# A change to a kernel

A Trainium2 kernel in Tile. Each change is traced through the code before it is run; then its result is given, and at the end why.

## The inputs

From the reference program:

~~~python
D_MODEL = 2048
BATCH = 1
SEQ = 256
DEPTH = 1
N_META = 16
N_HEADS = 16
HEAD_DIM = 128
D_ATTN = N_HEADS * HEAD_DIM
KV_RANK = 256
IDX_HEADS = 8
IDX_DIM = 64
TOPK_MAX = 256
POOL_WINDOWS = (2, 4, 8, 16)
N_POOL_GROUPS = 4
D_POOL = D_MODEL // 2
POOL_GROUP = D_POOL // N_POOL_GROUPS
D_FF = 4 * D_MODEL
Q_BLOCK = 128
EPS = 1e-6
SPLIT_SIZES = (D_ATTN, KV_RANK, IDX_HEADS * IDX_DIM, IDX_DIM, IDX_HEADS, D_POOL, D_MODEL, D_MODEL)
N_IN = sum(SPLIT_SIZES)
kernel_name = "hybrid_dsa_multiscale_pool_gated"
_drawn_inputs = setup_inputs
def setup_inputs(seed: int = 0) -> dict:
    key = jax.random.key(seed)
    ks = jax.random.split(key, 17)
    f32 = jnp.float32
    def nrm(k, shape, fan_in):
        return jax.random.normal(k, shape, f32) * (fan_in ** -0.5)
    def gain(k, shape):
        return 1.0 + 0.02 * jax.random.normal(k, shape, f32)
    return {
        "x": jax.random.normal(ks[0], (BATCH, SEQ, D_MODEL), f32),
        "meta_tokens": jax.random.normal(ks[1], (N_META, D_MODEL), f32),
        "norm_mix_g": gain(ks[2], (DEPTH, D_MODEL)),
        "w_in": nrm(ks[3], (DEPTH, D_MODEL, N_IN), D_MODEL),
        "kv_norm_g": gain(ks[4], (DEPTH, KV_RANK)),
        "idx_k_norm_g": gain(ks[5], (DEPTH, IDX_DIM)),
        "w_uk": nrm(ks[6], (DEPTH, N_HEADS, KV_RANK, HEAD_DIM), KV_RANK),
        "w_uv": nrm(ks[7], (DEPTH, N_HEADS, KV_RANK, HEAD_DIM), KV_RANK),
        "w_attn_o": nrm(ks[8], (DEPTH, D_ATTN, D_MODEL), D_ATTN),
        "w_pool": nrm(ks[9], (DEPTH, N_POOL_GROUPS, POOL_GROUP, POOL_GROUP), POOL_GROUP),
        "pool_scale": gain(ks[10], (DEPTH, D_POOL)),
        "w_pool_o": nrm(ks[11], (DEPTH, D_POOL, D_MODEL), D_POOL),
        "w_out": nrm(ks[12], (DEPTH, D_MODEL, D_MODEL), D_MODEL),
        "norm_mlp_g": gain(ks[13], (DEPTH, D_MODEL)),
        "w_mlp_in": nrm(ks[14], (DEPTH, D_MODEL, D_FF), D_MODEL),
        "w_mlp_out": nrm(ks[15], (DEPTH, D_FF, D_MODEL), D_FF),
        "final_norm_g": gain(ks[16], (D_MODEL,)),
    }
def setup_inputs(seed=0):
    import zlib
    import numpy as np
    out = dict(_drawn_inputs(seed))
    spreads = {}
    factors = {'norm_mix_g': 3.267,
     'kv_norm_g': 8.0,
     'idx_k_norm_g': 4.654,
     'pool_scale': 18.448,
     'norm_mlp_g': 10.769,
     'final_norm_g': 8.441}
    for name, (base, spread) in spreads.items():
        noise = np.random.default_rng([zlib.crc32(name.encode()), seed]).standard_normal(out[name].shape)
        drawn = base * np.exp(spread * noise) if base else spread * noise
        out[name] = __import__('jax').numpy.asarray(drawn.astype(out[name].dtype))
    for name, factor in factors.items():
        out[name] = (out[name] * factor).astype(out[name].dtype)
    return out
~~~

## The kernel

This version passes the check below. Parts that the changes do not touch are left out, as marked.

~~~python
# ... lines 1 to 4 stand in the diff
from concourse.masks import make_identity
from concourse._compat import with_exitstack
F32 = mybir.dt.float32
F32R = mybir.dt.float32r
AF = mybir.ActivationFunctionType
ALU = mybir.AluOpType
AX = mybir.AxisListType
PSUM = bass.MemoryType.PSUM
P = 128
D = 2048
KC = D // P
S = 256
NM = 16
L = S + NM
# ... lines 19 to 22 left out
IDIM = 64
TOPK = L // 4
# ... lines 25 to 27 left out
EPS = 1e-6
WIN = (2, 4, 8, 16)
C_Q = 0
C_KV = D
C_QI = C_KV + R
C_KI = C_QI + IH * IDIM
C_P = C_KI + IDIM + IH
C_GA = C_P + NG * GRP
C_GB = C_GA + D
N0 = NM + P
N1 = L
SC = N0 + N1
NEG = -1.5e38
REPL = -3.0e38
BIG = 3.0e38
NSLOT = 40
NPLAIN = 18
RAW_BUFS = 3
# ... lines 46 to 54 stand in the diff
        self.low = min(self.low, len(self.free))
        return t
    def put(self, t):
        self.free.append(t)
def flat(slot):
    return slot.rearrange("p a b -> p (a b)")
@with_exitstack
def decoder_layer(ctx, tc, x, meta, g_mix, w_in, kv_g, ik_g, w_uk, w_uv, w_ao, w_pool,
                  pool_scale, w_po, w_out, g_mlp, w1, w2, g_fin, out):
    nc = tc.nc
    x, out, w_in, w_ao, w_po, w_out, w1, w2 = x[0], out[0], w_in[0], w_ao[0], w_po[0], w_out[0], w1[0], w2[0]
    w_uk, w_uv, w_pool = w_uk[0], w_uv[0], w_pool[0]
    act = ctx.enter_context(tc.tile_pool(name="act", bufs=1))
# ... lines 68 to 81 stand in the diff
    def mbank():
        return pm.tile([P, 512], F32, tag="m", name="m")
    def split_psum(dst, ps, n, rows=P):
        A.copy(dst[:rows, 0, :n], ps)
        V.tensor_tensor(out=dst[:rows, 1, :n], in0=ps, in1=dst.bitcast(F32)[:rows, 0, :n], op=ALU.subtract)
    def split_sbuf(dst, src, n):
        A.copy(dst[:, 0, :n], src)
        V.tensor_tensor(out=dst[:, 1, :n], in0=src, in1=dst.bitcast(F32)[:, 0, :n], op=ALU.subtract)
    def split_scaled(dst, ps, n, col):
        A.activation(dst[:, 0, :n], ps, AF.Copy, scale=col)
        V.scalar_tensor_tensor(out=dst[:, 1, :n], in0=ps, scalar=col, in1=dst.bitcast(F32)[:, 0, :n],
                               op0=ALU.mult, op1=ALU.subtract)
    def split_stages(dst, src, n):
        return [lambda: A.copy(dst[:, 0, :n], src),
                lambda: V.tensor_tensor(out=dst[:, 1, :n], in0=src, in1=dst.bitcast(F32)[:, 0, :n],
                                        op=ALU.subtract)]
    def pair(ps, dst=None):
        b = evp.tile([P, S], F32, tag="b", bufs=3, name="b")
        t = evp.tile([P, S], F32, tag="t", bufs=5, name="t") if dst is None else dst
        return t, [lambda: A.copy(b, ps[:, 1]),
                   lambda: V.tensor_tensor(out=t, in0=ps[:, 0], in1=b, op=ALU.add)]
    def split_pair(dst, ps):
        t, st = pair(ps)
        return st + split_stages(dst, t, S)
    def wave(jobs):
        for w in range(max(len(st) + j for j, st in enumerate(jobs))):
            for j, st in enumerate(jobs):
                if 0 <= w - j < len(st):
                    st[w - j]()
    def mm3(ps, wh, wl, xh, xl, first, last):
        T.matmul(ps, wh, xh, start=first, stop=False)
# ... lines 113 to 120 stand in the diff
    ms = [plain.get() for _ in range(4)]
    def load_x(dst, s):
        for t in range(2):
# ... lines 124 to 132 stand in the diff
    G.dma_start(out=grow2[16:24, :], in_=gain_rows(pool_scale))
    G.dma_start(out=grow2[24:26, :], in_=gain_rows(kv_g))
    G.dma_start(out=grow2[26:27, 0:IDIM], in_=ik_g)
    G.dma_start(out=grow2[26:27, IDIM:P], in_=ik_g)
    gcol = cst.tile([P, 43], F32, name="gcol")
    units = deque()
    loading = [None]
    blocks = []
    class Block:
# ... lines 142 to 147 stand in the diff
            blocks.append(Block(u, src, shape, mm, pops))
        return blocks[-len(halves)]
    def load_unit(part=None):
        if units:
            if not part:
                u = units.popleft()
                u["raw"] = wraw.tile([P, 2048], F32, tag="raw", name="raw")
                loading[0] = u
            u = loading[0]
            if part is None:
                u["load"](u["raw"])
            else:
                u["load"](u["raw"], (2 * part, 2 * part + 2))
    def convert(i):
        if i >= len(blocks):
# ... lines 163 to 168 left out
    def split_block(b, i):
# ... lines 170 to 178 left out
        else:
            hi = wsp.tile([P, 1024], F32R, tag="hi", name="hi")
            lo = wsp.tile([P, 1024], F32R, tag="lo", name="lo")
            hv = hi[:, 0:a * n].rearrange("p (a n) -> p a n", a=a)
            lv = lo[:, 0:a * n].rearrange("p (a n) -> p a n", a=a)
            if i == 0:
                for kk in range(a):
                    A.copy(hv[:, kk], src[:, kk])
                    V.tensor_tensor(out=lv[:, kk], in0=src[:, kk], in1=hv.bitcast(F32)[:, kk], op=ALU.subtract)
                b.hi, b.lo = hv, lv
                return
            A.copy(hv, src)
            if POOL_FROM <= i < POOL_TO and a == 2:
                for e, kk in ((G, 1), (V, 0)):
                    e.tensor_tensor(out=lv[:, kk], in0=src[:, kk], in1=hv.bitcast(F32)[:, kk], op=ALU.subtract)
# ... lines 194 to 199 stand in the diff
    pools = deque()
    gates = deque()
    pool_a, pool_b = [], []
    def pop_side():
        if pool_b:
            pool_b.pop()()
        if pool_a:
            pool_b.append(pool_a.pop()())
        if side:
            if side[0][1] is None or side[0][1]():
                side.popleft()[0]()
        elif pools:
            pool_a.append(pool_tile(pools.popleft()))
        elif gates and not pool_b:
            sigmoid(gates.popleft())
    def w_unit(w, k0, c0, ncol, mm, last=False):
        def load(raw, ks=(0, 4)):
            a, b = ks
            nc.sync.dma_start(out=raw[:, a * ncol:b * ncol].rearrange("p (k n) -> p k n", n=ncol),
                              in_=w[(k0 + a) * P:(k0 + b) * P, c0:c0 + ncol].rearrange("(k p) n -> p k n", p=P))
# ... lines 220 to 226 stand in the diff
            def go(hi, lo):
                if k == 0:
                    st["ps"] = [gbank() for _ in range(tiles)]
                wides = [wide is not None and wide[j] for j in range(tiles)]
                pss = [st["ps"][j][:, 0:L] if wides[j] else st["ps"][j].rearrange("p (a n) -> p a n", a=2)
                       for j in range(tiles)]
                todo = [(j, kk) for j in range(tiles) for kk in range(2)]
                if k == 0 and lead:
                    todo.sort(key=lambda jk: jk[1])
                for j, kk in todo:
                    ps = pss[j]
                    xt, o = rhs(k + kk)
                    wh, wl = hi[:, kk, j * P:(j + 1) * P], lo[:, kk, j * P:(j + 1) * P]
                    f, l = k + kk == 0, k + kk == nk - 1
                    if wides[j]:
                        mm3(ps, wh, wl, xt[:, 0, :], xt[:, 1, :], f, l)
                    else:
# ... lines 244 to 250 stand in the diff
            b = w_unit(w, 4 * u, c0, ncol, mm, u == nk // 4 - 1)
            first = first or b
        return first
    def slab_n(w, k_base, c0, lhs, nk, done):
        st = {}
        def mm(k):
            kb = k - k_base
            def go(hi, lo):
                if kb == 0:
                    st["ps"] = [gbank() for _ in range(2)]
                for t in range(2):
                    ps = st["ps"][t]
                    for kk in range(2):
                        xh, xl = lhs(kb + kk, t)
                        f, l = kb + kk == 0, kb + kk == nk - 1
                        T.matmul(ps, xh, hi[:, kk], start=f, stop=False)
                        T.matmul(ps, xh, lo[:, kk], start=False, stop=False)
                        T.matmul(ps, xl, hi[:, kk], start=False, stop=l)
                if kb + 2 == nk:
                    wave([done(t, st["ps"][t]) for t in range(2)])
            return go
        first = None
        for u in range(nk // 4):
            b = w_unit(w, k_base + 4 * u, c0, 512, mm, u == nk // 4 - 1)
            first = first or b
        return first
    def slab_last(w, k_base, c0, lhs, nk, done):
        kept = []
        def half_mm(ps, t, i, c=slice(0, 512)):
            hi, lo = ([w[:, c] for w in part] for part in kept[i])
            for kk in range(2):
                xh, xl = lhs(2 * i + kk, t)
# ... lines 283 to 286 left out
        ps = []
        def mm(k):
            i = (k - k_base) // 2
            def go(hi, lo):
                if i == 0:
                    ps.extend(gbank() for _ in range(3))
                kept.append((hi, lo) if isinstance(hi, list) else ([hi[:, 0], hi[:, 1]], [lo[:, 0], lo[:, 1]]))
                half_mm(ps[0], 0, i)
                if i == nk // 2 - 1:
                    done(0, [ps[0][:, 0:256], ps[0][:, 256:512]])
                    for h in range(2):
                        for n in range(nk // 2):
                            half_mm(ps[1 + h][:, 0:256], 1, n, slice(256 * h, 256 * h + 256))
                    done(1, [ps[1][:, 0:256], ps[2][:, 0:256]])
# ... lines 301 to 321 left out
    def push_kv_norm():
        env = {}
# ... lines 324 to 346 left out
        def s4():
            kvf = kvraw["t"]
            for cc in range(2):
                t = slots.get()
                split_sbuf(t, kvf[:, cc, :], L)
                ckv.append(t)
            for k in ("sq", "r"):
                plain.put(env[k])
            plain.put(kvraw["t"])
        for f in (s0, s1, s2, s2b, s2c, s3, s4):
            push(f)
    def done_a2(j, ps):
        if j < 2:
            t = slots.get()
            qi.append(t)
            return split_pair(t, ps)
# ... lines 363 to 369 stand in the diff
        def s1():
            raw = kw["raw"]
            ps = mbank()
            for t in range(2):
                T.transpose(ps[:, t * P:(t + 1) * P], raw[:, 0, NM + t * P:NM + (t + 1) * P], ident)
            for t in range(2):
                A.activation(wn[t], ps[:, t * P + IDIM:t * P + IDIM + IH], AF.Copy, scale=r_w[:, t:t + 1])
            V.tensor_tensor(out=raw[0:IDIM, 1, :], in0=raw[0:IDIM, 0, :], in1=rbc[0:IDIM], op=ALU.mult)
        def s1b():
            env["sq"] = plain.get()
            A.activation(env["sq"][0:IDIM, 0, :], kw["raw"][0:IDIM, 1, :], AF.Square)
        def s2():
            raw = kw["raw"]
            ps = mbank()
            T.matmul(ps[:, 0:L], ones[0:IDIM, :], env["sq"][0:IDIM, 0, :], start=True, stop=True)
# ... lines 385 to 407 left out
        def score(h):
            def go():
                rl = flat(env["rl"][h % 2])
                b = (h % 2) * IDIM
                q, k = qi[h // 2], kw["k"]
                ps = mbank()
                for t, c0, n in ((0, 0, N0), (1, N0, N1)):
                    qh = q[b:b + IDIM, 0, t * P:(t + 1) * P]
                    ql = q[b:b + IDIM, 1, t * P:(t + 1) * P]
                    mm3(ps[:, c0:c0 + n], qh, ql, k[b:b + IDIM, 0, 0:n], k[b:b + IDIM, 1, 0:n], True, True)
                for t, c0, n in ((0, 0, N0), (1, N0, N1)):
                    A.activation(rl[:, c0:c0 + n], ps[:, c0:c0 + n], AF.Relu, scale=r_i[:, t:t + 1])
                if h > 0:
                    acc(h - 1)
            return go
        def acc(h):
# ... lines 424 to 444 left out
        def rnd(r):
            last = (r + 1) * 8 > TOPK
            def go():
                work = flat(env["work"])
                for t in range(2):
                    w0, n = SEC[t]
                    V.max(env["m8"][t], work[:, w0:w0 + n])
                    if last:
                        V.memset(env["m8"][t][:, TOPK % 8:8], BIG)
                        n += 8 - TOPK % 8
                    V.match_replace(work[:, w0:w0 + n], env["m8"][t], work[:, w0:w0 + n], REPL)
# ... lines 456 to 477 left out
    def kv_block(m):
        def load(raw):
            for kind, w in ((0, w_uk), (1, w_uv)):
                nc.sync.dma_start(out=raw[:, kind * 512:(kind + 1) * 512].rearrange("p (a e) -> p a e", e=DH),
                                  in_=w[2 * m:2 * m + 2].rearrange("h (c p) e -> p (h c) e", p=P))
        def go(hi, lo):
            hi = hi.rearrange("p k (h c e) -> p k h c e", h=2, c=2)
            lo = lo.rearrange("p k (h c e) -> p k h c e", h=2, c=2)
# ... lines 486 to 506 left out
        at, pops = KV_AT, 0
# ... lines 508 to 511 left out
    def push_attention():
        env = {}
        def s1(h):
            def go():
# ... lines 516 to 524 left out
                st = stp.tile([P, 8], F32, tag="st", name="st")
# ... lines 526 to 532 left out
        def s1b(h):
            sm, st = env[h]
            f = flat(sm)
            for t, c0, n in ((0, 0, N0), (1, N0, N1)):
                A.activation(f[:, c0:c0 + n], f[:, c0:c0 + n], AF.Exp, bias=st[:, t:t + 1],
                             accum_out=st[:, 2 + t:3 + t])
        def s2(h):
            sm, st = env[h]
# ... lines 541 to 544 left out
        def s3(h):
            def go():
# ... lines 547 to 564 left out
        def s4(h):
            def go():
# ... lines 567 to 585 left out
        def both(f, g):
            def go():
                for h in (f, g):
                    if h is not None:
                        h()
# ... lines 591 to 597 left out
    def done_q(s):
        def go(j, ps):
            t = slots.get()
            def last():
                qT[4 * s + j] = t
            return split_pair(t, ps) + [last]
# ... lines 604 to 612 left out
    def done_ga(s):
        def go(j, ps):
            if j % 2 == 0:
                ga.append(plain.get())
            return scaled_pair(half(ga, 4 * s + j), ps)
# ... lines 618 to 625 left out
    def done_gb(s):
        def go(j, ps):
            if j % 2 == 0:
                bq.append(plain.get())
            b = half(bq, 4 * s + j)
            if s == 3 and j == 3:
                for k in range(KC):
                    slots.put(hT[k])
            if j % 2 == 0:
                return scaled_pair(b, ps)
            return scaled_pair(b, ps) + [lambda t=bq[-1]: gates.append(t)]
# ... lines 637 to 640 left out
    def done_p(s):
        def go(j, ps):
            i = 4 * s + j
            if i % 2 == 0:
                praw.append(plain.get())
            return [scaled(praw[i // 2][:, i % 2, :], ps, L), lambda: pools.append(i)]
        return go
    def pool_tile(i):
        g = i // 2
        p = praw[i // 2][:, i % 2, :]
        tmp = plain.get()
# ... lines 652 to 670 left out
    def pool_blocks():
        def load(raw):
            nc.sync.dma_start(out=raw.rearrange("p (a n) -> p a n", n=GRP),
                              in_=w_pool.rearrange("g (c p) n -> p (g c) n", p=P))
        def mm(hf):
            def go(hi, lo):
                for g in range(2):
                    gg = 2 * hf + g
                    for j in range(2):
                        ps = gbank()[:, 0:S]
                        for c in range(2):
                            y = yT[2 * gg + c]
                            mm3(ps, hi[:, 2 * g + c, j * P:(j + 1) * P], lo[:, 2 * g + c, j * P:(j + 1) * P],
                                y[:, 0, 0:S], y[:, 1, 0:S], c == 0, c == 1)
                        t = slots.get()
                        split_scaled(t, ps, S, gcol[:, 32 + 2 * gg + j:33 + 2 * gg + j])
                        bp.append(t)
                    for c in range(2):
                        slots.put(yT.pop(2 * gg + c))
# ... lines 690 to 692 left out
        add_unit(load, [(src(hf), (4, GRP), mm(hf), 0) for hf in range(2)])
# ... lines 694 to 696 left out
    def done_e(s):
        def go(j, ps):
            b = half(bq, 4 * s + j)
            if s == 3 and j == 3:
                for t in bp:
                    slots.put(t)
            t, st = pair(ps)
            return st + [lambda: V.tensor_tensor(out=b, in0=t, in1=b, op=ALU.mult)]
# ... lines 705 to 708 left out
    def done_d(s):
        def go(j, ps):
            i = 4 * s + j
            g, b = half(ga, i), half(bq, i)
            t = slots.get()
            a, st = pair(ps)
            def last():
                mg.append(t)
                if i % 2:
                    plain.put(ga[i // 2])
                    plain.put(bq[i // 2])
                if i == KC - 1:
                    for h in range(H):
                        slots.put(oT[h])
            return st + [lambda: V.tensor_tensor(out=a, in0=a, in1=g, op=ALU.mult),
                         lambda: V.tensor_tensor(out=a, in0=a, in1=b, op=ALU.add)] + split_stages(t, a, S) + [last]
        return go
    hr = [[None] * 4 for _ in range(2)]
    ss = cst.tile([P, 2, 5], F32, name="ss")
    V.memset(ss, 0.0)
# ... lines 729 to 735 stand in the diff
                G.dma_start(out=flat(hr[t][s])[:, 0:512], in_=x[t * P:(t + 1) * P, s * 512:(s + 1) * 512])
    def lhs_mg(k, t):
        return mg[k][:, 0, t * P:(t + 1) * P], mg[k][:, 1, t * P:(t + 1) * P]
    def square_piece(t, s):
# ... lines 740 to 748 stand in the diff
            def last():
                push(lambda: square_piece(t, s))
                if t == 1:
                    for c in range(4):
                        push(lambda c=c: h2_chunk(4 * s + c))
                    if s == 3:
                        push(norm2_stat)
                        for m in mg:
                            slots.put(m)
            return [lambda: V.tensor_tensor(out=f, in0=ps, in1=f, op=ALU.add), last]
        return go
    def h2_chunk(c):
        s, cc = c // 4, c % 4
        ps = mbank()
        for t in range(2):
            T.transpose(ps[:, t * P:(t + 1) * P], flat(hr[t][s])[:, cc * P:(cc + 1) * P], ident)
# ... lines 765 to 810 stand in the diff
            t = plain.get()
            G.dma_start(out=flat(t)[:, 0:512],
                        in_=g_fin[s * 512:(s + 1) * 512].partition_broadcast(P))
# ... lines 814 to 845 stand in the diff
    for s in range(3):
        slab_t(w_in, C_Q + s * 512, 4, rhs_h, done=done_q(s))
    for s in range(4):
        slab_t(w_in, C_GA + s * 512, 4, rhs_h, done=done_ga(s))
        if s == 1:
            slab_t(w_in, C_Q + 3 * 512, 4, rhs_h, done=done_q(3))
    for s in range(2):
        slab_t(w_in, C_P + s * 512, 4, rhs_h, done=done_p(s), wide=(1, 1, 1, 1))
    for s in range(4):
        slab_t(w_in, C_GB + s * 512, 4, rhs_h, done=done_gb(s))
    for m in range(H // 2):
        kv_block(m)
    pool_blocks()
    for s in range(4):
        b = slab_t(w_po, s * 512, 4, rhs_bp, nk=8, done=done_e(s))
        if s == 0:
            b.pre = close_gates
    for s in range(4):
        slab_t(w_ao, s * 512, 4, rhs_o, done=done_d(s))
    for s in range(4):
        b = slab_n(w_out, 0, s * 512, lhs_mg, KC, done_out(s))
        if s == 0:
            b.pre = reload_x
    for gi in range(4):
        n = len(blocks)
        mlp_group(gi)
        if gi == 3:
            blocks[n].pre = load_gf
    for b in blocks:
        if all(u is not b.unit for u in units):
            units.append(b.unit)
    rcol = cst.tile([P, 3], F32, name="rcol")
# ... lines 878 to 886 stand in the diff
        A.copy(gcol[:, 16:43], ps[:, 0:27])
    def stat(s, t, on_act):
        rows = NM if t == 2 else P
        src = flat(ms[s] if t == 2 else xs[t][s])[0:rows, 0:512]
        j = plain.get()
        if on_act:
            A.activation(flat(j)[0:rows, 0:512], src, AF.Square, accum_out=sm1[0:rows, t, s:s + 1])
        else:
            V.tensor_tensor_reduce(out=flat(j)[0:rows, 0:512], in0=src, in1=src, scale=1.0, scalar=0.0,
                                   op0=ALU.mult, op1=ALU.add, accum_out=sm1[0:rows, t, s:s + 1])
        plain.put(j)
    def norm1_stat():
        V.tensor_reduce(rcol, sm1, axis=AX.X, op=ALU.add)
        V.tensor_scalar(rcol, rcol, 1.0 / D, EPS, op0=ALU.mult, op1=ALU.add)
# ... lines 901 to 910 left out
        for dst, c in ((r_q, DH), (r_i, IDIM), (r_w, IH)):
            V.tensor_scalar_mul(dst, rcol[:, 0:2], c ** -0.5)
    def norm1_rows():
        ps = mbank()
# ... lines 915 to 921 left out
        ps = mbank()
# ... lines 923 to 936 left out
    ps = mbank()
# ... lines 938 to 940 left out
        chunk_in(c)
    convert(0)
    for c in range(2, 4):
        chunk_in(c)
    convert(1)
    order = [(s, t) for s in range(4) for t in (0, 1)] + [(s, 2) for s in range(4)]
    for i in range(0, 12, 2):
        push(lambda i=i: (stat(*order[i], True), stat(*order[i + 1], i >= 8)))
    push(norm1_stat)
    push(gains2)
    push(norm1_recip)
    push(lambda: None)
    push(norm1_rows)
# ... lines 954 to 959 stand in the diff
            convert(i + 3)
        if i > 0:
            for _ in range(b.pops):
                pop_side()
        b.mm(b.hi, b.lo)
        if b.split_late:
            convert(i + 3)
        if i < 6:
            chunk_in(2 * i + 4)
            chunk_in(2 * i + 5)
            convert(i + 2)
_INS = ['x', 'meta_tokens', 'norm_mix_g', 'w_in', 'kv_norm_g', 'idx_k_norm_g', 'w_uk', 'w_uv', 'w_attn_o',
        'w_pool', 'pool_scale', 'w_pool_o', 'w_out', 'norm_mlp_g', 'w_mlp_in', 'w_mlp_out', 'final_norm_g']
_OUTS = [((1, 256, 2048), 'float32')]
def kernel(**inputs):
# ... lines 975 to 980 left out
    arrays, args = {}, []
    for name in _INS:
        a = _np.ascontiguousarray(inputs[name])
        arrays[f"in_{name}_dram"] = a
        args.append(nc.dram_tensor(f"in_{name}_dram", a.shape, _mybir.dt.from_np(a.dtype), kind="ExternalInput").ap())
    for i, (shape, dtype) in enumerate(_OUTS):
        dt = _mybir.dt.from_np(_np.dtype(dtype))
        args.append(nc.dram_tensor(f"out_{i}_dram", shape, dt, kind="ExternalOutput").ap())
# ... lines 989 to 992 left out
~~~

## The check

Each version is built for the chip and then run in the instruction-level simulator with its race detector on. The run must end, and the outputs must be finite and agree with the reference within bounds. A version can fail by a data race, a semaphore race, a deadlock, NaN or inf, wrong values, a read of memory that it has not written, or a refusal by the build. The simulator fills memory that was never written with NaN and refuses most reads of bytes that still belong to an earlier tile. Tile gives a tile its slot at its first write; tiles of one tag take their slots in the order in which the code first writes them, while other ready work may be reordered; a deadlock over slots is found when the kernel is built.

## Change 1, to the kernel above

~~~diff
--- before.py
+++ after.py
@@ -1,4 +1,5 @@
-from collections import deque
+from contextlib import ExitStack
+from collections import defaultdict, deque
 import concourse.bass as bass
 import concourse.tile as tile
 from concourse import mybir
@@ -46,9 +47,12 @@
 KV_AT = 51
 WARM = 9
 POOL_FROM, POOL_TO = 20, 112
+NWORK = 20
+SUMS = (1, 3, 5, 6)
+WALK = ((0, 1, 2, 3, 4, 5, 6, 7), (1, 0, 3, 2, 5, 4, 6, 7))
 class Slots:
-    def __init__(self, pool, n, dtype, name):
-        self.free = deque(pool.tile([P, 2, L], dtype, name=f"{name}{i}") for i in range(n))
+    def __init__(self, pool, n, dtype, name, w=L):
+        self.free = deque(pool.tile([P, 2, w], dtype, name=f"{name}{i}") for i in range(n))
         self.low = n
     def get(self):
         t = self.free.popleft()
@@ -68,14 +72,17 @@
     cst = ctx.enter_context(tc.tile_pool(name="cst", bufs=1))
     wraw = ctx.enter_context(tc.tile_pool(name="wraw", bufs=RAW_BUFS))
     wsp = ctx.enter_context(tc.tile_pool(name="wsp", bufs=4))
-    ptp = ctx.enter_context(tc.tile_pool(name="ptp", bufs=2))
     evp = ctx.enter_context(tc.tile_pool(name="evp", bufs=1))
     stp = ctx.enter_context(tc.tile_pool(name="stp", bufs=4))
+    early = ExitStack()
+    ptp = early.enter_context(tc.tile_pool(name="ptp", bufs=2))
+    fpl = early.enter_context(tc.tile_pool(name="fpl", bufs=1))
+    ecst = early.enter_context(tc.tile_pool(name="ecst", bufs=1))
     pg = ctx.enter_context(tc.tile_pool(name="pg", bufs=5, space=PSUM))
     pm = ctx.enter_context(tc.tile_pool(name="pm", bufs=3, space=PSUM))
     ctx.enter_context(tc.manual_schedule())
     slots = Slots(act, NSLOT, F32R, "r")
-    plain = Slots(act, NPLAIN, F32, "f")
+    plain = Slots(fpl, NPLAIN, F32, "f")
     V, A, T, G = nc.vector, nc.scalar, nc.tensor, nc.gpsimd
     def gbank():
         return pg.tile([P, 512], F32, tag="g", name="g")
@@ -113,8 +120,8 @@
         T.matmul(ps, wh, xl, start=False, stop=False)
         T.matmul(ps, wl, xh, start=False, stop=last)
     ident = cst.tile([P, P], F32, name="ident")
-    dup = cst.tile([IDIM, P], F32, name="dup")
-    ones = cst.tile([P, P], F32, name="ones")
+    dup = ecst.tile([IDIM, P], F32, name="dup")
+    ones = ecst.tile([P, P], F32, name="ones")
     V.memset(ones, 1.0)
     make_identity(nc, ident)
     xs = [[plain.get() for _ in range(4)] for _ in range(2)]
@@ -124,9 +131,9 @@
             nc.sync.dma_start(out=flat(dst[t][s])[:, 0:512], in_=x[t * P:(t + 1) * P, s * 512:(s + 1) * 512])
     def gain_rows(g):
         return g.rearrange("o (c p) -> (o c) p", p=P)
-    grow = cst.tile([KC, P], F32, name="grow")
+    grow = ecst.tile([KC, P], F32, name="grow")
     A.dma_start(out=grow, in_=gain_rows(g_mix))
-    grow2 = cst.tile([27, P], F32, name="grow2")
+    grow2 = ecst.tile([27, P], F32, name="grow2")
     for s in range(4):
         G.dma_start(out=flat(ms[s])[0:NM, 0:512], in_=meta[:, s * 512:(s + 1) * 512])
     G.dma_start(out=grow2[0:16, :], in_=gain_rows(g_mlp))
@@ -142,6 +149,7 @@
         def __init__(self, unit, src, shape, mm, pops=1, pre=None):
             self.unit, self.src, self.shape, self.mm, self.pops, self.pre = unit, src, shape, mm, pops, pre
             self.split_late = self.keep = False
+            self.sums = self.extra = None
     def add_unit(load, halves):
         u = {"load": load, "left": len(halves)}
         for src, shape, mm, pops in halves:
@@ -194,6 +202,8 @@
             else:
                 V.tensor_tensor(out=lv, in0=src, in1=hv.bitcast(F32), op=ALU.subtract)
             b.hi, b.lo = hv, lv
+            if b.extra is not None:
+                b.extra()
     side = deque()
     def push(fn, ready=None):
         side.append((fn, ready))
@@ -220,7 +230,7 @@
         def src(hf):
             return lambda raw: raw[:, 2 * hf * ncol:2 * (hf + 1) * ncol].rearrange("p (k n) -> p k n", k=2)
         return add_unit(load, [(src(hf), (2, ncol), mm(k0 + 2 * hf), 0 if last and hf else 1) for hf in range(2)])
-    def slab_t(w, c0, tiles, rhs, nk=KC, done=None, wide=None, lead=False):
+    def slab_t(w, c0, tiles, rhs, nk=KC, done=None, wide=None, lead=False, more=None):
         ncol = tiles * P
         st = {}
         def mm(k):
@@ -244,7 +254,8 @@
                         T.matmul(ps, wh, xt[:, :, o:o + S], start=f, stop=False)
                         T.matmul(ps[:, 0], wl, xt[:, 0, o:o + S], start=False, stop=l)
                 if k + 2 == nk:
-                    wave([done(j, pss[j]) for j in range(tiles)])
+                    jobs = [done(j, pss[j]) for j in range(tiles)]
+                    wave(jobs + (more() if more else []))
             return go
         first = None
         for u in range(nk // 4):
@@ -363,7 +374,7 @@
         kw["raw"] = plain.get()
         push_index()
         return [lambda: A.copy(kw["raw"][:, 0, :], ps)]
-    bias = cst.tile([P, SC], F32, name="bias")
+    bias = ecst.tile([P, SC], F32, name="bias")
     SEC = ((0, N0), (N0 + 4, N1))
     def push_index():
         env = {}
@@ -729,7 +740,12 @@
     ssum = cst.tile([P, 2], F32, name="ssum")
     rstd = cst.tile([P, 2], F32, name="rstd")
     h2 = [None] * KC
+    late = {}
     def reload_x():
+        nonlocal plain
+        early.close()
+        late["pool"] = ctx.enter_context(tc.tile_pool(name="late", bufs=1, reuse_waits="tile"))
+        plain = Slots(late["pool"], NWORK, F32, "w", S)
         for s in range(4):
             for t in range(2):
                 hr[t][s] = plain.get()
@@ -740,9 +756,10 @@
         j = plain.get()
         A.activation(flat(j)[:, 0:512], flat(hr[t][s])[:, 0:512], AF.Square, accum_out=ss[:, t, s:s + 1])
         plain.put(j)
-    def mean_sq(t=slice(0, 2)):
-        V.tensor_reduce(ssum[:, t], ss[:, t], axis=AX.X, op=ALU.add)
-        V.tensor_scalar(ssum[:, t], ssum[:, t], 1.0 / D, EPS, op0=ALU.mult, op1=ALU.add)
+    def mean_sq(t=slice(0, 2), dst=None):
+        dst = ssum if dst is None else dst
+        V.tensor_reduce(dst[:, t], ss[:, t], axis=AX.X, op=ALU.add)
+        V.tensor_scalar(dst[:, t], dst[:, t], 1.0 / D, EPS, op0=ALU.mult, op1=ALU.add)
     def done_out(s):
         def go(t, ps):
             f = flat(hr[t][s])[:, 0:512]
@@ -765,46 +782,246 @@
         h2[c] = slots.get()
         split_scaled(h2[c], ps[:, 0:S], S, gcol[:, 16 + c:17 + c])
     r2sq = cst.tile([P, 2], F32, name="r2sq")
+    msq = cst.tile([P, 2], F32, name="msq")
     def norm2_stat():
-        mean_sq()
-        V.reciprocal(r2sq, ssum)
+        mean_sq(dst=msq)
+        V.reciprocal(r2sq, msq)
+        for s in range(4):
+            for t in range(2):
+                push(lambda s=s, t=t: scale_up(t, s))
+    def scale_up(t, s):
+        r = hr[t][s]
+        c = ("12", "11", "22", "21")[2 * t + s % 2]
+        acc[s // 2, c] = r
+        A.activation(flat(r)[:, 0:512], flat(r)[:, 0:512], AF.Copy, scale=msq[:, t:t + 1])
     def rhs_h2(k):
         return h2[k], 0
+    hooks = defaultdict(list)
+    acc = {}
+    hc = hr
+    CROSS = {"11": (0, 1), "12": (0, 0), "21": (1, 1), "22": (1, 0)}
+    def at(i, fn, *args):
+        hooks[i].append(lambda: fn(*args))
+    def mm_n(ps, xh, xl, wh, wl, first, last):
+        T.matmul(ps, xh, wh, start=first, stop=False)
+        T.matmul(ps, xh, wl, start=False, stop=False)
+        T.matmul(ps, xl, wh, start=False, stop=last)
+    def sums_tile(tag):
+        return late["pool"].tile([P, 1024], F32, tag=tag, name=tag)
+    def mix_unit(k0, c0, summed, mms):
+        def load(raw):
+            nc.sync.dma_start(out=raw.rearrange("p (k n) -> p k n", n=1024),
+                              in_=w2[k0 * P:(k0 + 2) * P, c0:c0 + 1024].rearrange("(k p) n -> p k n", p=P))
+        def two(v):
+            return v.rearrange("p (k n) -> p k n", k=2)
+        if not summed:
+            add_unit(load, [(lambda raw, kk=kk: two(raw[:, kk * 1024:(kk + 1) * 1024]), (2, 512), mms[kk], 0)
+                            for kk in range(2)])
+            return
+        tt = {}
+        add_unit(load, [(lambda raw: two(tt["a"]), (2, 512), mms[0], 0),
+                        (lambda raw: two(tt["b"]), (2, 512), mms[1], 0),
+                        (lambda raw: two(raw[:, 512:1536]), (2, 512), mms[2], 0)])
+        ba, bb, bc = blocks[-3:]
+        def sums_a():
+            raw = ba.unit["raw"]
+            tt["a"] = sums_tile("ta")
+            V.tensor_tensor(out=two(tt["a"]), in0=two(raw[:, 512:1536]),
+                            in1=raw[:, 0:512].unsqueeze(1).to_broadcast([P, 2, 512]), op=ALU.add)
+        def sums_b():
+            raw = ba.unit["raw"]
+            tt["b"] = sums_tile("tb")
+            V.tensor_tensor(out=tt["b"][:, 0:512], in0=tt["a"][:, 0:512], in1=raw[:, 1024:1536], op=ALU.add)
+            V.tensor_tensor(out=tt["b"][:, 512:1024], in0=tt["b"][:, 0:512], in1=raw[:, 1536:2048], op=ALU.add)
+        def extra():
+            raw = bc.unit["raw"]
+            bc.hi2 = late["pool"].tile([P, 512], F32R, tag="xh", name="xh")
+            bc.lo2 = late["pool"].tile([P, 512], F32R, tag="xl", name="xl")
+            A.copy(bc.hi2, raw[:, 1536:2048])
+            V.tensor_tensor(out=bc.lo2, in0=raw[:, 1536:2048], in1=bc.hi2.bitcast(F32), op=ALU.subtract)
+        ba.sums, bb.sums, bc.extra = sums_a, sums_b, extra
+        mms[3].append(bc)
+    def mix_group(gi, n, hid, comb, bank):
+        walk = WALK[n]
+        final = (gi, n) in ((2, 1), (3, 0))
+        f = len(blocks)
+        last_s = max(x for x in range(8) if walk[x] in SUMS)
+        first_s = min(x for x in range(8) if walk[x] in SUMS)
+        first_c = min(x for x in range(8) if walk[x] not in SUMS)
+        starts = []
+        def part(c, t, i):
+            return hid[c][:, i, t * P:(t + 1) * P]
+        def a(c, t):
+            return part(c, t, 0), part(c, t, 1)
+        def c_mm(p, kk, x):
+            def go(hi, lo):
+                for c in ("22", "21", "12", "11"):
+                    t, h = CROSS[c]
+                    mm_n(bank[c], *a(2 * p + kk, t), hi[:, h], lo[:, h], kk == 0 and x == (first_c if c == "22" else 0), x == 7 and kk == 1)
+            return go
+        def s_mm(p, x):
+            own = []
+            ka, kb = 2 * p, 2 * p + 1
+            fr, la = x == first_s, x == last_s
+            def cb(i):
+                v = comb[p][i // 2]
+                return v[:, 0, (i % 2) * P:(i % 2 + 1) * P], v[:, 1, (i % 2) * P:(i % 2 + 1) * P]
+            def go_a(hi, lo):
+                mm_n(bank["5"], *cb(1), hi[:, 0], lo[:, 0], fr, la)
+                mm_n(bank["7"], *cb(0), hi[:, 1], lo[:, 1], fr, la)
+            def go_b(hi, lo):
+                mm_n(bank["6"], *cb(2), hi[:, 0], lo[:, 0], fr, la)
+                mm_n(bank["21"], *a(kb, 1), hi[:, 1], lo[:, 1], x == 0, False)
+            def go_c(hi, lo):
+                mm_n(bank["1"], *a(ka, 0), hi[:, 0], lo[:, 0], fr, la)
+                mm_n(bank["12"], *cb(3), hi[:, 1], lo[:, 1], x == 0, False)
+                mm_n(bank["11"], *a(kb, 0), own[0].hi2, own[0].lo2, x == 0, False)
+            return [go_a, go_b, go_c, own]
+        for x, p in enumerate(walk):
+            starts.append(len(blocks))
+            if p in SUMS:
+                mix_unit(gi * KC + 2 * p, n * 1024, True, s_mm(p, x))
+            else:
+                mix_unit(gi * KC + 2 * p, n * 1024, False, [c_mm(p, kk, x) for kk in range(2)])
+        e = len(blocks)
+        def drain(c):
+            first = gi == 0 and c not in CROSS
+            r = plain.get()
+            if first:
+                acc[n, c] = r
+            A.copy(flat(r)[:, 0:512], bank[c])
+            if not first:
+                d = flat(acc[n, c])[:, 0:512]
+                G.dma_start(out=d, in_=flat(r)[:, 0:512], accum_op=ALU.add)
+                plain.put(r)
+        if n == 0:
+            def get_c():
+                bank["22"] = gbank()
+                for c in ("21", "12", "11"):
+                    bank[c] = mbank()
+            def get_p():
+                for c in ("5", "7", "6", "1"):
+                    bank[c] = gbank()
+            at(f - 3, get_c)
+            at(f, get_p)
+        ls = starts[last_s]
+        if not final:
+            for i, c in ((ls + 2, "5"), (ls + 2, "7"), (ls + 3, "6"), (ls + 4, "1"), (e, "22"), (e, "21"),
+                         (e, "12"), (e, "11")):
+                at(i, drain, c)
+        else:
+            env = {}
+            def tmp(k):
+                env[k] = plain.get()
+                return flat(env[k])[:, 0:512]
+            def add(dst, ps, o, op=ALU.add):
+                V.tensor_tensor(out=dst, in0=ps, in1=o, op=op)
+            def v(k):
+                return flat(env[k])[:, 0:512]
+            def f1():
+                A.copy(tmp("p1"), bank["1"])
+                add(tmp("u"), bank["6"], v("p1"), ALU.subtract)
+                add(tmp("q"), bank["7"], v("u"))
+            def f2():
+                add(v("u"), bank["5"], v("u"))
+                add(tmp("w"), bank["5"], v("q"))
+                for c, k in (("22", "w"), ("21", "q"), ("12", "u"), ("11", "p1")):
+                    d = flat(acc[n, c])[:, 0:512]
+                    add(d, d, v(k), ALU.subtract if c == "21" else ALU.add)
+                    plain.put(env.pop(k))
+            def out(c):
+                t, h = CROSS[c]
+                d = flat(acc[n, c])[:, 0:512]
+                add(d, bank[c], d)
+                if gi == 3:
+                    push(lambda: final_pre(t, 2 * n + h))
+            at(ls + 3, f1)
+            at(ls + 4, f2)
+            for c in ("22", "21", "12", "11"):
+                at(e, out, c)
+    def join(n):
+        def v(c):
+            return flat(acc[n, c])[:, 0:512]
+        for d, c, op in (("6", "1", ALU.subtract), ("7", "6", ALU.add), ("6", "5", ALU.add), ("5", "7", ALU.add),
+                         ("12", "6", ALU.add), ("21", "7", ALU.subtract), ("22", "5", ALU.add), ("11", "1", ALU.add)):
+            push(lambda d=d, c=c, op=op: V.tensor_tensor(out=v(d), in0=v(d), in1=v(c), op=op))
+        def done():
+            for c in ("6", "7", "5", "1"):
+                plain.put(acc.pop((n, c)))
+        push(done)
     def mlp_group(gi):
         hid = []
+        comb = {}
+        us = {}
         def done_1(s):
-            def go(j, ps):
+            sp = [p for p in (2 * s, 2 * s + 1) if p in SUMS]
+            def stages(j, ps):
+                c = 4 * s + j
                 t = slots.get()
                 hid.append(t)
-                u, st = pair(ps)
+                dst = None
+                if c // 2 in sp:
+                    if c % 2 == 0:
+                        us[c // 2] = late["pool"].tile([P, 512], F32, tag="us", name="us")
+                    dst = us[c // 2][:, (c % 2) * S:(c % 2 + 1) * S]
+                u, st = pair(ps, dst)
                 def last():
                     if gi == 3 and len(hid) == KC and j == 3:
                         for c in range(KC):
                             slots.put(h2[c])
                 return st + [lambda: V.scalar_tensor_tensor(out=u, in0=u, scalar=0.0, in1=u, op0=ALU.max,
                                                             op1=ALU.mult)] + split_stages(t, u, S) + [last]
-            return go
+            def combs(p):
+                u = us[p]
+                cs = late["pool"].tile([P, 512], F32, tag="cs", name="cs")
+                comb[p] = [slots.get(), slots.get()]
+                u4 = u.rearrange("p (a n) -> p a n", n=P)
+                c4 = cs.rearrange("p (a n) -> p a n", n=P)
+                tt = V.tensor_tensor
+                return [lambda: None, lambda: None,
+                        lambda: tt(out=c4[:, 0:2], in0=u4[:, 1:2].to_broadcast([P, 2, P]), in1=u4[:, 0:4:3],
+                                   op=ALU.subtract),
+                        lambda: tt(out=c4[:, 2], in0=u4[:, 0], in1=c4[:, 1], op=ALU.subtract),
+                        lambda: tt(out=c4[:, 3], in0=u4[:, 2], in1=c4[:, 2], op=ALU.subtract)] + \
+                    split_stages(comb[p][0], cs[:, 0:S], S) + split_stages(comb[p][1], cs[:, S:2 * S], S)
+            def go(j, ps):
+                if j < 3:
+                    return stages(j, ps)
+                st = stages(j, ps)
+                return st
+            return go, sp, combs
         def lhs_hid(k, t):
             return hid[k][:, 0, t * P:(t + 1) * P], hid[k][:, 1, t * P:(t + 1) * P]
         def done_2(s):
             def go(t, ps):
-                f = flat(hr[t][s])[:, 0:512]
-                def last():
-                    if s == 3 and t == 1:
-                        for m in hid:
-                            slots.put(m)
-                    if gi == 3:
-                        push(lambda: final_pre(t, s))
-                return [lambda: V.scalar_tensor_tensor(out=f, in0=ps, scalar=r2sq[:, t:t + 1], in1=f,
-                                                       op0=ALU.mult, op1=ALU.add), last]
+                f = flat(hc[t][s])[:, 0:512]
+                return [lambda: V.tensor_tensor(out=f, in0=ps, in1=f, op=ALU.add),
+                        lambda: push(lambda: final_pre(t, s))]
             return go
+        if gi in (2, 3):
+            at(len(blocks) + 3, join, 3 - gi)
         for s in range(4):
-            slab_t(w1, gi * D + s * 512, 4, rhs_h2, done=done_1(s))
-        for s in range(4):
-            if gi < 3 or s < 3:
-                slab_n(w2, gi * KC, s * 512, lhs_hid, KC, done_2(s))
-            else:
-                slab_last(w2, gi * KC, s * 512, lhs_hid, KC, final)
+            done, sp, combs = done_1(s)
+            slab_t(w1, gi * D + s * 512, 4, rhs_h2, done=done, more=lambda sp=sp, combs=combs: [combs(p) for p in sp])
+        bank = {}
+        mix_group(gi, 0, hid, comb, bank)
+        if gi < 3:
+            mix_group(gi, 1, hid, comb, bank)
+            def free():
+                for m in hid:
+                    slots.put(m)
+                for v in comb.values():
+                    for m in v:
+                        slots.put(m)
+            at(len(blocks), free)
+        else:
+            def free():
+                for v in comb.values():
+                    for m in v:
+                        slots.put(m)
+            at(len(blocks), free)
+            slab_n(w2, gi * KC, 1024, lhs_hid, KC, done_2(2))
+            slab_last(w2, gi * KC, 1536, lhs_hid, KC, final)
     gf = []
     def load_gf():
         for s in range(4):
@@ -814,32 +1031,36 @@
             gf.append(t)
         A.activation(rstd, ssum, AF.Sqrt)
     def final_pre(t, s):
-        square_piece(t, s)
-        f = flat(hr[t][s])[:, 0:512]
-        V.tensor_tensor(out=f, in0=f, in1=flat(gf[s])[:, 0:512], op=ALU.mult)
+        f = flat(hc[t][s])[:, 0:512]
+        j = plain.get()
+        A.activation(flat(j)[:, 0:512], f, AF.Square, scale=r2sq[:, t:t + 1], accum_out=ss[:, t, s:s + 1])
+        plain.put(j)
+        V.scalar_tensor_tensor(out=f, in0=f, scalar=r2sq[:, t:t + 1], in1=flat(gf[s])[:, 0:512],
+                               op0=ALU.mult, op1=ALU.mult)
     def final(t, ps):
-        f = flat(hr[t][3])
+        f = flat(hc[t][3])
         o = plain.get()
         j = plain.get()
         g = flat(gf[3])
         cols = (slice(0, 256), slice(256, 512))
         for i, c in enumerate(cols):
-            V.scalar_tensor_tensor(out=f[:, c], in0=ps[i], scalar=r2sq[:, t:t + 1], in1=f[:, c],
-                                   op0=ALU.mult, op1=ALU.add)
-            A.activation(flat(j)[:, c], f[:, c], AF.Square, accum_out=ss[:, t, 3 + i:4 + i])
-        V.tensor_tensor(out=flat(o)[:, cols[0]], in0=f[:, cols[0]], in1=g[:, cols[0]], op=ALU.mult)
+            V.tensor_tensor(out=f[:, c], in0=ps[i], in1=f[:, c], op=ALU.add)
+            A.activation(flat(j)[:, c], f[:, c], AF.Square, scale=r2sq[:, t:t + 1], accum_out=ss[:, t, 3 + i:4 + i])
+        V.scalar_tensor_tensor(out=flat(o)[:, cols[0]], in0=f[:, cols[0]], scalar=r2sq[:, t:t + 1],
+                               in1=g[:, cols[0]], op0=ALU.mult, op1=ALU.mult)
         mean_sq(slice(t, t + 1))
         A.activation(rstd[:, t:t + 1], ssum[:, t:t + 1], AF.Sqrt)
-        V.tensor_tensor(out=flat(o)[:, cols[1]], in0=f[:, cols[1]], in1=g[:, cols[1]], op=ALU.mult)
+        V.scalar_tensor_tensor(out=flat(o)[:, cols[1]], in0=f[:, cols[1]], scalar=r2sq[:, t:t + 1],
+                               in1=g[:, cols[1]], op0=ALU.mult, op1=ALU.mult)
         V.reciprocal(rstd[:, t:t + 1], rstd[:, t:t + 1])
         for s in range(4):
-            f = flat(o if s == 3 else hr[t][s])[:, 0:512]
+            f = flat(o if s == 3 else hc[t][s])[:, 0:512]
             if s == 1:
                 A.activation(f, f, AF.Copy, scale=rstd[:, t:t + 1])
             else:
                 V.tensor_scalar_mul(f, f, rstd[:, t:t + 1])
         for s in range(4):
-            f = flat(o if s == 3 else hr[t][s])[:, 0:512]
+            f = flat(o if s == 3 else hc[t][s])[:, 0:512]
             nc.sync.dma_start(out=out[t * P:(t + 1) * P, s * 512:(s + 1) * 512], in_=f)
     slab_t(w_in, C_KV, 4, rhs_h, done=done_a1, wide=(1, 1, 0, 0), lead=True)
     slab_t(w_in, C_QI + 256, 3, rhs_h, done=done_a2, wide=(0, 0, 1))
@@ -878,9 +1099,9 @@
     r_q = cst.tile([P, 2], F32, name="r_q")
     r_i = cst.tile([P, 2], F32, name="r_i")
     r_w = cst.tile([P, 2], F32, name="r_w")
-    rbc = cst.tile([P, L], F32, name="rbc")
+    rbc = ecst.tile([P, L], F32, name="rbc")
     sm1 = cst.tile([P, 3, 4], F32, name="sm1")
-    diag = cst.tile([P, 2, P], F32, name="diag")
+    diag = ecst.tile([P, 2, P], F32, name="diag")
     def gains2():
         ps = mbank()
         T.transpose(ps[:, 0:27], grow2, ident[0:27, 0:27])
@@ -954,6 +1175,10 @@
     for i, b in enumerate(blocks):
         if b.pre is not None:
             b.pre()
+        for fn in hooks.pop(i, ()):
+            fn()
+        if i + 4 < len(blocks) and blocks[i + 4].sums is not None:
+            blocks[i + 4].sums()
         if i == 6:
             convert(8)
         if i >= 6 and not b.split_late:
~~~

### Trace

1. Hunks in order.
 - `Slots` gains a width `w`. Pools `ptp`, `fpl` and `ecst` go on an ExitStack `early`; `plain` sits in `fpl`; `dup, ones, grow, grow2, bias, rbc, diag` sit in `ecst`.
 - `Block` gains `sums` and `extra`; `split_block` calls `extra`; `slab_t` gains `more`.
 - `reload_x` closes `early`, opens pool `late` (`reuse_waits="tile"`) and rebinds `plain` to 20 tiles of [P,2,256].
 - `mean_sq` gains `dst`; `msq` is new; `scale_up` multiplies the residual by `msq`.
 - `mix_unit`, `mix_group`, `drain` and `join` replace most of the w2 slabs with a seven-product scheme, using tags ta, tb, xh, xl, us, cs.
 - `final_pre` and `final` apply `r2sq`. The main loop runs hooks, and sums four blocks ahead.

2. Algebra, with t the row half, k halves ka, kb, and h the column half. Unit raw is [ka h0 | ka h1 | kb h0 | kb h1] = B11, B12, B21, B22 at 0, 512, 1024, 1536. u4 holds blocks ka t0, ka t1, kb t0, kb t1 = A11, A21, A12, A22. `c4[:, 0:2]` = u4[1] − u4[0:4:3] = (A21−A11, A21−A22). c4[2] = A11−c4[1] = A11−A21+A22. c4[3] = A12−c4[2] = A12−A11+A21−A22.

3. Weight sums. `sums_a`: in0 = (B12, B21), in1 = B11 broadcast, giving ta = (B12+B11, B21+B11). `sums_b`: tb0 = ta0+B21 = B11+B12+B21, and tb1 = tb0+B22. Products follow:
 - "5" = (A21−A22)(B11+B12)
 - "7" = (A21−A11)(B11+B21)
 - "6" = (A11−A21+A22)(B11+B12+B21)
 - bank 21 += A22·tb1
 - bc is `raw[:, 512:1536]` = (B12, B21), so hi[:,0] = B12 and hi[:,1] = B21.

4. `go_c`: "1" = A(ka,0)·hi0 = A11·B12; "12" += c4[3]·B21; "11" += A(kb,0)·hi2 = A12·B22. Question: is the layout ordinary? C11 should be A11B11+A12B21. But `CROSS` has "11": (0, 1), meaning t=0, h=1, so its target is A11B12+A12B22 = "1" + A12·B22, as `join` has it ("11" += "1"). "12" is (0,0): target A11B11+A12B21.

5. Combine per `join`: 6' = 6−1; 7' = 7+6'; 6'' = 6'+5; 5' = 5+7'; 12 += 6''; 21 −= 7'; 22 += 5'; 11 += 1. Check 12 = c4[3]B21 + P6 − P1 + P5.
 P6 = A11(B11+B12+B21) + (A22−A21)(B11+B12+B21); adding P5 cancels (A21−A22)(B11+B12). Left: A11B11+A11B12+A11B21+(A22−A21)B21. Subtract A11B12, add (A12−A11+A21−A22)B21: A11B11+A12B21. Correct.

6. "21" = (1,1), target A21B12+A22B22. 7' = P6−P1+P7 = A11B11+A11B21+(A22−A21)(B11+B12+B21)+(A21−A11)(B11+B21) = A22(B11+B12+B21) − A21B12. A22·tb1 minus that = A22B22+A21B12. Correct. "22" = (1,0): 7'+P5 = A22(B11+B12+B21) − A21B12 + A21B11+A21B12 − A22B11 − A22B12 = A22B21+A21B11. Correct.

7. Final form f1/f2: p1 = P1; u = P6−p1; q = P7+u; u = P5+u; w = P5+q; 22 += w, 21 −= q, 12 += u, 11 += p1. This agrees. For gi 2 n 1 and gi 3 n 0 the earlier partial sums of acc 5, 6, 7, 1 must have been joined. `join(3−gi)`: at gi=2 join(1), which holds gi 0 and 1 for n=1; at gi=3 join(0), which holds gi 0, 1, 2. Both complete, and `final` is exactly (2,1) and (3,0). For gi=3 n=1 the plain slabs 2, 3 add straight to hr.

8. Does `scale_up` map hr to acc rightly? c = ("12","11","22","21")[2t + s%2]: t0 s0 → "12" (h0); t0 s1 → "11" (h1); t1 → "22", "21". Consistent. Scaling: the sum is msq·x + relu²-part; r2sq = 1/msq restores x + r2sq·part. The old `mean_sq` wrote ssum and the old `load_gf` ran `A.activation(rstd, ssum, AF.Sqrt)` on it. Now `norm2_stat` writes msq, so the question is who writes `ssum` before `load_gf`.

9. `ssum = cst.tile([P, 2], F32, name="ssum")` is allocated, and no memset of it stands in the printed lines (only `V.memset(ss, 0.0)`). The writers of ssum printed: `mean_sq` with dst None. Its callers: `norm2_stat`, now `mean_sq(dst=msq)`, and `final`, `mean_sq(slice(t, t + 1))`, at the end. `load_gf` is `blocks[n].pre` for gi=3, long before `final`. Its last line `A.activation(rstd, ssum, AF.Sqrt)` is context in the diff and stays.

10. Can an unseen line write ssum? The block around it is `ss`, memset, `ssum`, `rstd`, `h2`, `late`, `reload_x`: the hunk @@ 729 prints these contiguously. Lines 740–748 and 765–810 all stand in the diff, as do 814–845. The left-out spans 878–940 concern norm1, and 301–724 precede the definition of ssum as a local; a closure there could name it, but those parts handle attention and pool. So no printed write of ssum precedes the read, where formerly `mean_sq()` in `norm2_stat` supplied it. It is a table warm-up whose result is overwritten in `final`, but the read itself is of never-written SBUF.

11. Remaining places. Banks: pg has 5, pm 3. Group n=0 takes one g bank for "22", three m banks, then four g banks: 8 live, one each, fitting. For n=1 the same bank tiles are reused with a new `start`. The first "22" start is at `first_c` (x=0 for walk 0; x=1 in walk 1, whose first p is 1, a sums unit, untouched on "22"). "21", "12", "11" start at x == 0 in either kind. For c_mm `kk == 0 and x == 0`: fine. Last stop at x=7: walk[7]=7, a c unit, so closed.

12. P banks drained at ls+2..ls+4: 6 is the last sums x (walk[6]=6), with blocks ls, ls+1, ls+2 for a, b, c. The hook at i runs before block i's matmuls: 5 and 7 finish at ls, drained at ls+2; 6 at ls+1, drained at ls+3; 1 at ls+2, drained at ls+3 or ls+4. Good. f1 at ls+3 reads 1, 6, 7. Good.

13. Plain count of 20: 8 residual + 8 product tiles = 16, one drain temporary, one square temporary. At gi=3, join(1) has freed 4 and join(0) another 4; 8+4 gf+4 temporaries = 16. Fits. `load_gf` is the pre of the gi=3 first block, while n=0 products still hold 4: 8+4+4=16.

14. `drain`'s `G.dma_start(..., accum_op=ALU.add)` goes through GpSimd, which the Trainium skill names as the queue allowed to accumulate; the same accumulator is next touched a group later, and Tile orders it by dependency.

15. Weighing: the algebra, banks and drains hold. The fault is the warm-up `A.activation(rstd, ssum, AF.Sqrt)` reading `ssum` with its only earlier writer redirected to `msq`. It is certain on every schedule, since `final` comes after `load_gf` in program order. The simulator fills unwritten memory with NaN; the bytes never had a writer, so the forecast is a read of memory never written, rather than a NaN reaching an output, as `final` overwrites rstd.

Verdict before the run: it reads memory that it has not written, or goes out of bounds (chance of passing: 6 in 100).

### Result

The version read memory that it had not written, or went out of bounds.

~~~text
RuntimeError: Attempt to read data for sbuf tensor ssum_174 (id: 74) accessed memory that's uninitialized
~~~

## Trying a fix

Steps 8 to 10 and 15 found this fault: the uninitialized tensor `ssum_174` is `ssum`, read by the Sqrt warm-up in `load_gf`. That warm-up needs a written, positive [P, 2] operand; `msq`, which took over from `ssum` in `norm2_stat`, is one.

~~~diff
--- before.py
+++ after.py
@@ -1030,5 +1030,5 @@
                         in_=g_fin[s * 512:(s + 1) * 512].partition_broadcast(P))
             gf.append(t)
-        A.activation(rstd, ssum, AF.Sqrt)
+        A.activation(rstd, msq, AF.Sqrt)
     def final_pre(t, s):
         f = flat(hc[t][s])[:, 0:512]
~~~

`norm2_stat` writes both columns of `msq` before the MLP groups, so the warm-up reads written positive values, and `final` still fills `ssum` before using it. The patch adds no tile and no space. The remaining risk is a fault after the start of group 3 that the stop hid, such as the last combination; the traced algebra and counts speak against it. Chance of passing: 85 in 100.

The patched version passed the check.

The run confirms that reading `msq` cures the fault: every byte the warm-up reads now has a writer, and nothing of the change is given up. It was not run on a chip. The forecast's "before the MLP groups" is false: `norm2_stat` is pushed by the last w_out block, so it runs during the first group's blocks, which is still before `load_gf`. No other place needs mending.

## Why change 1 failed

The deciding rule is the check's own: an activation's read of float32 memory that no instruction has written is refused, even where the result is later discarded. Before the change, `mean_sq()` in `norm2_stat` filled both columns of `ssum` ahead of `load_gf`, and that protected the warm-up.

A chip would likely lose nothing (not run). `final` writes each `ssum` column and then recomputes each `rstd` column with `A.activation(rstd[:, t:t + 1], ssum[:, t:t + 1], AF.Sqrt)` before any printed use. The early result is discarded, and the Trainium skill's ScalarE page gives NaN and infinities ordinary special results. Only the checker objects.

The trace in hindsight. The forecast was right, by the real cause. Steps 8 to 10 decided it: the writer redirected to `msq`, the untouched read in `load_gf`, and the search for another writer. The message settles step 10's doubt about a closure in the left-out lines; until then that part was a guess. Step 10 also misplaces some lines, without effect on its conclusion: the hunk @@ 729 begins at `ssum`, while `ss` and its memset stand in the listing just above it, and lines 878 to 886 are not left out but stand in the diff.

Step 14 is false where it says "the same accumulator is next touched a group later". After `gi == 1`, `n == 1` drains at block `e`, and `at(len(blocks) + 3, join, 3 - gi)` for `gi == 2` queues adds on those accumulators from block `e + 3`. Its "Tile orders it by dependency" quotes no line; the patched version passes with the same accumulating DMA.

Recounting the product algebra, the eight banks and the 20 work tiles gives the trace's values.

To carry over. When a change sends a helper's result to a new buffer through a destination argument, list every remaining reader of the old buffer and find its first writer in program order, including reads whose result is later overwritten.
